# A change to a kernel

A Trainium2 kernel in raw Bass for eight cores. Each change is traced through the code before it is run; then its result is given, and at the end why.

## The inputs

From the reference program:

~~~python
D_MODEL = 1024
BATCH = 32
SEQ = 256
DEPTH = 1
DEC_BATCH = 8
DEC_SEQ = 4096
PAST_LEN = 512
GRID_W = 64
D_RNN = 1024
RNN_HEADS = 16
RNN_HEAD_DIM = D_RNN // RNN_HEADS
CONV_W = 4
CONV_LEFT = 2
LRU_C = 8.0
D_GMLP = 1024
GMLP_GROUPS = 8
GMLP_GROUP_DIM = D_GMLP // GMLP_GROUPS
CHUNK = 128
D_FF = 2816
N_MOD = 9
EPS = 1e-6
IN_COLS = 2 * D_RNN + 2 * D_GMLP + 2 * D_MODEL
IN_SPLITS = (D_RNN, 2 * D_RNN, 2 * D_RNN + D_GMLP, 2 * D_RNN + 2 * D_GMLP,
             2 * D_RNN + 2 * D_GMLP + D_MODEL)
kernel_name = "hybrid_rglru_gmlp_diffusion_step"
def setup_inputs(seed: int = 0) -> dict:
    key = jax.random.key(seed)
    ks = jax.random.split(key, 40)
    nrm = lambda k, shape, s: jax.random.normal(k, shape, jnp.float32) * s
    gain = lambda k, shape: 1.0 + 0.02 * jax.random.normal(k, shape, jnp.float32)
    L = DEPTH
    a0 = jax.random.uniform(ks[18], (L, 2, D_RNN), jnp.float32, 0.9, 0.999)
    return {
        "x_prompt": nrm(ks[0], (BATCH, SEQ, D_MODEL), 1.0),
        "x_sample": nrm(ks[1], (DEC_BATCH, DEC_SEQ, D_MODEL), 1.0),
        "state_rnn_fwd": nrm(ks[2], (DEC_BATCH, DEPTH, D_RNN), 1.0),
        "state_rnn_bwd": nrm(ks[3], (DEC_BATCH, DEPTH, D_RNN), 1.0),
        "c": nrm(ks[4], (DEC_BATCH, D_MODEL), 1.0),
        "c_ctx": nrm(ks[5], (D_MODEL,), 1.0),
        "w_mod": nrm(ks[6], (L, D_MODEL, N_MOD * D_MODEL), D_MODEL ** -0.5),
        "b_mod": nrm(ks[7], (L, N_MOD * D_MODEL), 0.02),
        "norm1": gain(ks[8], (L, D_MODEL)),
        "norm2": gain(ks[9], (L, D_MODEL)),
        "norm3": gain(ks[10], (L, D_MODEL)),
        "ff1_gate": nrm(ks[11], (L, D_MODEL, D_FF), D_MODEL ** -0.5),
        "ff1_up": nrm(ks[12], (L, D_MODEL, D_FF), D_MODEL ** -0.5),
        "ff1_down": nrm(ks[13], (L, D_FF, D_MODEL), D_FF ** -0.5),
        "w_in": nrm(ks[14], (L, D_MODEL, IN_COLS), D_MODEL ** -0.5),
        "conv_w": nrm(ks[15], (L, CONV_W, D_RNN), CONV_W ** -0.5),
        "conv_b": nrm(ks[16], (L, D_RNN), 0.02),
        "w_r": nrm(ks[17], (L, 2, RNN_HEADS, RNN_HEAD_DIM, RNN_HEAD_DIM), RNN_HEAD_DIM ** -0.5),
        "b_r": nrm(ks[19], (L, 2, D_RNN), 0.02),
        "w_i": nrm(ks[20], (L, 2, RNN_HEADS, RNN_HEAD_DIM, RNN_HEAD_DIM), RNN_HEAD_DIM ** -0.5),
        "b_i": nrm(ks[21], (L, 2, D_RNN), 0.02),
        "lam": jnp.log(a0 / (1.0 - a0)),
        "gmlp_norm": gain(ks[22], (L, D_GMLP)),
        "w_s": nrm(ks[23], (L, GMLP_GROUPS, CHUNK, CHUNK), CHUNK ** -0.5),
        "b_s": gain(ks[24], (L, GMLP_GROUPS, CHUNK)),
        "w_br": nrm(ks[25], (L, D_RNN, D_MODEL), D_RNN ** -0.5),
        "w_bg": nrm(ks[26], (L, D_GMLP, D_MODEL), D_GMLP ** -0.5),
        "w_out": nrm(ks[27], (L, D_MODEL, D_MODEL), D_MODEL ** -0.5),
        "ff2_gate": nrm(ks[28], (L, D_MODEL, D_FF), D_MODEL ** -0.5),
        "ff2_up": nrm(ks[29], (L, D_MODEL, D_FF), D_MODEL ** -0.5),
        "ff2_down": nrm(ks[30], (L, D_FF, D_MODEL), D_FF ** -0.5),
        "norm_f": gain(ks[31], (D_MODEL,)),
    }
~~~

## The kernel

This version passes the check below. Parts that the changes do not touch are left out, as marked.

~~~python
import contextlib
import math
import numpy as np
import concourse.bass as bass
import concourse.mybir as mybir
from concourse.bass_utils import run_bass_kernel_spmd
F32 = mybir.dt.float32
BF16 = mybir.dt.bfloat16
I32 = mybir.dt.int32
AF = mybir.ActivationFunctionType
ALU = mybir.AluOpType
D = 1024
DFF = 2816
NJ = DFF // 128
# ... lines 15 to 21 stand in the diff
R_CW, R_CB, R_BR, R_BI, R_LAM, R_SF, R_SB = 128, 160, 168, 184, 200, 216, 224
class Lazy:
    def __init__(self, vb, f):
        self.vb = vb
        self.f = f
    def get(self):
        return self.f(self.vb.b)
# ... lines 29 to 34 left out
def res(x):
    return x.get() if isinstance(x, Lazy) else x
class Prog:
    ENG = ("pe", "act", "dve", "pool", "sp")
# ... lines 39 to 46 left out
    def add(self, eng, emit, reads=(), writes=(), dma=False, dur=0.1, tbl=None, cost=0.0, vbs=()):
# ... lines 48 to 83 left out
        self.ops.append(dict(eng=eng, emit=emit, dma=dma, deps=deps, dur=dur, tbl=tbl, cost=cost, vbs=vbs, t=self.now, i=i,
                             grp=g, first=g is not None and self.first))
    def schedule(self, nbanks, lat, pe_lat, dma_lat, switch, bias):
# ... lines 87 to 108 left out
        def at(e, i):
# ... lines 110 to 127 left out
        while len(order) < n:
# ... lines 129 to 146 left out
            t0, e = best
# ... lines 148 to 166 left out
            dur = op["dur"]
# ... lines 168 to 183 left out
            if op["dma"]:
                st = max(end, dma_free)
# ... lines 186 to 210 left out
    def build(self, nc, stack, dma_ring):
# ... lines 212 to 227 left out
        for i, op in enumerate(ops):
# ... lines 229 to 231 left out
            for d in sorted(op["deps"], reverse=True):
# ... lines 233 to 243 left out
                waits.append(d)
# ... lines 245 to 302 left out
        def _(e):
            run("sp", e)
def build_nc():
    nc = bass.Bass("TRN2", target_bir_lowering=False)
    P = Prog()
    def din(name, shape):
        return nc.dram_tensor(name, list(shape), F32, kind="ExternalInput").ap()
    def dout(name, shape):
        return nc.dram_tensor(name, list(shape), F32, kind="ExternalOutput").ap()
    def dscr(name, shape, dt):
        return nc.dram_tensor(name, list(shape), dt, kind="Internal").ap()
# ... lines 314 to 321 left out
    stb_d = dout("stb", [128, 32])
    PIECES = {"mod": (18, 4096), "gu1": (11, 4096), "wd1": (8, 2816), "wx": (2, 4096), "wg": (2, 4096),
              "wv": (2, 4096), "wu": (2, 4096), "f1": (4, 4096), "f2": (4, 4096), "wo": (2, 4096),
              "gu2": (11, 4096), "wd2": (8, 2816)}
    WSRC = {k: din("w_" + k, [n, 128, m]) for k, (n, m) in PIECES.items()}
    WSCR = {k: dscr("s_" + k, [n, 128, m], BF16) for k, (n, m) in PIECES.items() if k != "mod"}
    XA = dscr("XA", [NT, 128, 4096], F32)
# ... lines 329 to 334 stand in the diff
    with contextlib.ExitStack() as top:
        INFO = {}
        cur = [16640]
        def al(name, shape, dt, at=None):
            n = int(np.prod(shape[1:])) * (2 if dt == BF16 else 4)
            off = cur[0] if at is None else at
            if at is None:
                cur[0] += (n + GR - 1) // GR * GR
            h = nc.alloc_sbuf_tensor_at(name, list(shape), dt, offset=off)
            INFO[h[:].name] = (off, 2 if dt == BF16 else 4)
            return h
        PS = top.enter_context(nc.psum_tensor("PS", [128, 8, 512], F32))
        psname = PS[:].name
        def keys(ap):
            if isinstance(ap, Lazy):
                return [("vb", ap.vb.i)]
            st = ap.ap
            row = st[0][0]
            lo = hi = ap.offset % row
            for step, n in st[1:]:
                d = step * (n - 1)
                if d < 0:
                    lo += d
                else:
                    hi += d
            base, sz = INFO[ap.name]
            return range((base + lo * sz) // GR, (base + hi * sz + sz - 1) // GR + 1)
        def ks(*aps):
            out = []
            for a in aps:
                if a is not None and not isinstance(a, (int, float)):
                    out.extend(keys(a))
            return out
        def vbs(*aps):
# ... lines 369 to 379 left out
        def bank(v):
            return Lazy(v, lambda b: PS[:, b, :])
        def bankc(v, lo, hi):
            return Lazy(v, lambda b: PS[:, b, lo:hi])
        def mm(out, pairs, rd, start=True, stop=True, claim=(), before=None):
            def emit(e):
# ... lines 386 to 394 left out
        def act(out, in_, func, bias=None, scale=None, accum=None, claim=()):
            def emit(e):
                kw = {}
                if bias is not None:
                    kw["bias"] = bias
                if scale is not None:
                    kw["scale"] = scale
                if accum is not None:
                    kw["accum_out"] = accum
                return e.activation(out=out, in_=res(in_), func=func, **kw)
            P.add("act", emit, ks(in_, bias, scale), ks(out, accum, *claim), dur=0.17 + 0.00085 * cols(out) + (0.1 if bias is not None else 0.0),
                  tbl=TSET[func], vbs=vbs(in_))
        def tt(eng, out, in0, in1, op):
            P.add(eng, lambda e: e.tensor_tensor(out=out, in0=res(in0), in1=res(in1), op=op), ks(in0, in1), ks(out),
                  dur=0.15 + 0.00104 * cols(out), vbs=vbs(in0, in1))
        def ts(eng, out, in0, s1, s2, op0, op1=None):
            if op1 is None:
                P.add(eng, lambda e: e.tensor_scalar(out=out, in0=res(in0), scalar1=s1, scalar2=None, op0=op0), ks(in0, s1), ks(out),
                      dur=0.15 + 0.0008 * cols(out), vbs=vbs(in0))
            else:
                P.add(eng, lambda e: e.tensor_scalar(out=out, in0=res(in0), scalar1=s1, scalar2=s2, op0=op0, op1=op1),
                      ks(in0, s1, s2), ks(out), dur=0.15 + 0.0008 * cols(out), vbs=vbs(in0))
        def stt(out, in0, scalar, in1, op0, op1):
            P.add("dve", lambda e: e.scalar_tensor_tensor(out=out, in0=res(in0), scalar=scalar, in1=res(in1), op0=op0, op1=op1),
                  ks(in0, scalar, in1), ks(out), dur=0.18 + 0.0011 * cols(out), vbs=vbs(in0, in1))
        def cp(eng, out, in_):
            P.add(eng, lambda e: e.tensor_copy(out=out, in_=res(in_)), ks(in_), ks(out), dur=0.12 + 0.0005 * cols(out), vbs=vbs(in_))
        def memset(eng, ap, val):
            P.add(eng, lambda e: e.memset(ap, val), (), ks(ap), dur=0.1 + 0.0005 * cols(ap))
        ISSUE = {"sp": 0.08, "act": 0.08, "pool": 0.9}
        def dcost(ap, scale):
            sz = 2 if ap.dtype == BF16 else 4
            n = 1
            for _, m in ap.ap:
                n *= m
# ... lines 430 to 436 stand in the diff
        XM = al("XM", [128, 8, 512], BF16)
        HM = al("HM", [128, 8, 512], BF16)
        YG = al("YG", [128, 8, 512], BF16)
        ZB = al("ZB", [128, 8, 512], BF16)
        SQ = al("SQ", [128, 8, 512], BF16)
        NW = 4
        WR = [al("WR%d" % i, [128, 4096], BF16) for i in range(NW)]
        off = lambda t: INFO[t[:].name][0]
        hoff = [cur[0], cur[0] + NJ * 1024]
        H = [al("H%d" % i, [128, NJ, 512], BF16) for i in range(2)]
        M2 = [al("M2%d" % i, [128, 8, 512], F32, at=hoff[i]) for i in range(2)]
        VN = [al("VN%d" % i, [128, 4, D], BF16, at=hoff[i]) for i in range(2)]
        UT = [al("UT%d" % i, [128, 512], F32, at=hoff[0] + 8192 + 2048 * i) for i in range(4)]
        soff = cur[0]
        cur[0] = soff + 25344
        class Pool:
            def __init__(self, tag, spec):
                self.r = {}
                for nm, (n, cols, dt, at) in spec.items():
                    sz = cols * (2 if dt == BF16 else 4)
                    self.r[nm] = [al("%s%s%d" % (tag, nm, i), [128, cols], dt, at=at + sz * i) for i in range(n)]
                self.i = {nm: 0 for nm in spec}
            def get(self, nm):
                i = self.i[nm]
                self.i[nm] = i + 1
                return self.r[nm][i % len(self.r[nm])]
        o = hoff[1]
        PF = Pool("F", {"TH": (8, 520, F32, o), "TI": (8, 520, F32, o + 16640), "BB": (3, 520, F32, o + 33280),
                        "XC": (3, 520, F32, o + 39520), "XCB": (2, 528, BF16, o + 45760), "HF": (3, 512, F32, o + 39520)})
        assert o + 47872 <= cur[0]
# ... lines 467 to 479 stand in the diff
        NTMP = 4
        TMP = [al("TMP%d" % i, [128, 512], F32) for i in range(NTMP)]
        BD = al("BD", [128, 2, 2, 8, 128], BF16)
        GVB = al("GVB", [128, D], F32)
        WST = al("WST", [128, 8, 128], BF16)
        BSH = al("BSH", [2, 8, 128], BF16)
# ... lines 486 to 494 left out
        ONES = al("ONES", [128, 128], BF16)
# ... lines 496 to 510 left out
        def temp():
            t = TMP[tcnt[0] % NTMP]
            tcnt[0] += 1
            return t
# ... lines 515 to 523 left out
        def piece(kind, idx, first=False):
# ... lines 525 to 543 left out
        def mod_group(i, slots=None, stage=None):
            b = nb()
            for h in range(2):
# ... lines 547 to 560 left out
                def emit(e, w=w, h=h):
# ... lines 562 to 577 left out
        def norm_sq(xg, hh):
            act(SQ[:, 4 * hh:4 * hh + 4, :], xg[:, 4 * hh:4 * hh + 4, :], AF.Square)
        def norm_mm():
            b = nb()
            mm(bank(b), [(ONES[:], SQ[:, m, :]) for m in range(8)], [SQ[:], ONES[:]])
            return b
        rcnt = [0]
        def norm_rs(b, rs):
            rcnt[0] += 1
            P.grp, P.first = ("R", rcnt[0]), True
            act(rs[:], bank(b), AF.Ln, bias=EPSC[:, 0:1], scale=1.0 / D)
            P.first = False
            act(rs[:], rs[:], AF.Exp, scale=-0.5)
            P.grp = None
        def norm_apply(t, xg, k, rs, out, m, tm=None):
            c_ = cond(t)
            tm = temp() if tm is None else tm
            stt(tm[:], xg[:, m, :], NS[:, c_, k, m:m + 1], rs[:], ALU.mult, ALU.mult)
            act(out[:, m, :], tm[:], AF.Identity, bias=sh_ap(c_, k, m))
        def pos_add(t, xg, m):
            if t >= 8:
                return
            v = xg[:, m, :].rearrange("p (a b) -> p a b", b=64)
            if m < 4:
                tv = TAB[:, m, 8 * t:8 * t + 8].unsqueeze(2).broadcast_to([128, 8, 64])
            else:
                tv = TAB[:, m - 4, :].unsqueeze(1).broadcast_to([128, 8, 64])
            tt("dve", v, v, tv, ALU.add)
        def ff_gu(which, tiles, first):
            hold = {}
            def step(j):
                if j % 2 == 0:
                    hold["w"] = piece("gu%d" % which, j // 2, first)
                w = hold["w"]
                jj = j % 2
                for (xm, h) in tiles:
                    bg = nb()
                    bu = nb()
                    wv = w[:].rearrange("p (a k n) -> p a k n", a=2, k=8)
                    sg = temp()
                    for (b, a) in ((bg, 0), (bu, 1)):
                        mm(bank(b), [(wv[:, a, kc, jj * 128:(jj + 1) * 128], xm[:, kc, :]) for kc in range(8)], [w[:], xm[:]],
                           claim=(sg[:],) if a == 0 else (), before=bg if a == 1 else None)
                    act(sg[:], bank(bg), AF.Silu)
                    tt("dve", h[:, j, :], sg[:], bank(bu), ALU.mult)
            return [(3.45 * len(tiles), lambda j=j: step(j)) for j in range(NJ)]
        def ff_d(which, tiles, first):
            def step(m):
                w = piece("wd%d" % which, m, first)
                for (t, xg, h) in tiles:
                    b = nb()
                    cut = NJ - 3 if m == 0 else NJ
                    mm(bank(b), [(w[:, j * 128:(j + 1) * 128], h[:, j, :]) for j in range(cut)],
                       [w[:, 0:2816], h[:, 0:cut, :]], stop=(cut == NJ))
                    if cut < NJ:
                        mm(bank(b), [(w[:, j * 128:(j + 1) * 128], h[:, j, :]) for j in range(cut, NJ)],
                           [w[:, 0:2816], h[:, cut:NJ, :]], start=False)
                    stt(xg[:, m, :], bank(b), GH[:, cond(t), 0 if which == 1 else 2, m:m + 1], xg[:, m, :], ALU.mult, ALU.add)
            return [(4.75 * len(tiles), lambda m=m: step(m)) for m in range(8)]
# ... lines 637 to 644 left out
        def wx_slice(pl, c, first):
            sl = pl.get("WX")
            i, q = c // 4, c % 4
            src = slice(q * 1024, (q + 1) * 1024)
            if first:
                ld("pool", sl[:], WSRC["wx"][i][:, src], cast=True)
                st("sp", WSCR["wx"][i][:, src], sl[:], [("W", "wx", i, q)])
            else:
                ld("sp", sl[:], WSCR["wx"][i][:, src], [("W", "wx", i, q)])
            return sl, 0
        def conv(pl, p, c, hm, w, o, jobs):
            b = nb()
            xc = pl.get("XC")
            xcb = pl.get("XCB")
            mm(bank(b), [(w[:, o + kc * 128:o + (kc + 1) * 128], hm[:, kc, :]) for kc in range(8)], [w[:, o:o + 1024], hm[:]],
               claim=(xc[:, 0:512],))
            W = width(p)
            tap = lambda k: vt(R_CW + 8 * k + c)
            if p < 8:
                act(xc[:, 0:512], bank(b), AF.Identity, bias=vt(R_CB + c), scale=tap(3))
                if p == 7:
                    ts("dve", xc[:, 512:513], bankc(b, 511, 512), tap(2), vt(R_CB + c), ALU.mult, ALU.add)
                for k in (2, 1, 0):
                    n0 = 3 - k
                    stt(xc[:, n0:512], bankc(b, 0, 512 - n0), tap(k), xc[:, n0:512], ALU.mult, ALU.add)
                    if p == 7 and k < 2:
                        stt(xc[:, 512:513], bankc(b, 510 + k - 1, 510 + k), tap(k), xc[:, 512:513], ALU.mult, ALU.add)
                    if p > 0:
                        stt(xc[:, 0:n0], XRC[:, c, k:3], tap(k), xc[:, 0:n0], ALU.mult, ALU.add)
                if p < 7:
                    cp("dve", XRC[:, c, 0:3], bankc(b, 509, 512))
            else:
                act(xc[:, 0:512], bank(b), AF.Identity, bias=vt(R_CB + c), scale=tap(2))
                x3 = xc[:, 0:512].rearrange("p (s l) -> p s l", l=256)
                for k, lo, hi in ((1, 1, 256), (0, 2, 256), (3, 0, 255)):
                    stt(x3[:, :, lo:hi], Lazy(b, lambda q, k=k, lo=lo, hi=hi: PS[:, q, :].rearrange("p (s l) -> p s l", l=256)[:, :, lo + k - 2:hi + k - 2]),
                        tap(k), x3[:, :, lo:hi], ALU.mult, ALU.add)
            act(xcb[:, 0:W], xc[:, 0:W], AF.Copy)
            jobs[(p, c)] = (xc, xcb)
        def gate(pl, p, c, d, xcv, jobs, s0=0, W=512):
            xc, xcb = xcv
            dc = 8 * d + c
            th = pl.get("TH")
            ti = pl.get("TI")
            spans = [(0, 512)] + ([(512, 513)] if W > 512 else [])
            for lo, hi in spans:
# ... lines 691 to 697 stand in the diff
            W = j["W"]
            stt(j["ti"][:, 0:W], j["ti"][:, 0:W], 1.0, j["xc"], ALU.add, ALU.mult)
        def ex1(pl, j, g):
            W, dc = j["W"], j["dc"]
            A = j["th"][:, 0:W]
            j["bb"] = pl.get("BB")
            P.grp, P.first = g, True
            act(A, A, AF.Exp, bias=L4[:, dc:dc + 1], scale=L4[:, dc:dc + 1], claim=(j["bb"][:, 0:W],))
            P.grp, P.first = None, False
            j["g"] = g
            stt(j["bb"][:, 0:W], A, 0.99999994, A, ALU.min, ALU.mult)
        def ex2(j):
            B = j["bb"][:, 0:j["W"]]
            P.grp = j["g"]
            act(B, B, AF.Ln, bias=ONEC[:, 0:1], scale=-1.0)
            P.grp = None
        def ex3(j):
            B = j["bb"][:, 0:j["W"]]
            P.grp = j["g"]
            act(B, B, AF.Exp, bias=LNH[:, 0:1], scale=0.5)
            P.grp = None
        def bx(j):
            W = j["W"]
            tt("dve", j["bb"][:, 0:W], j["bb"][:, 0:W], j["ti"][:, 0:W], ALU.mult)
        def scan(out, a, b, init):
            P.add("dve", lambda e: e.tensor_tensor_scan(out=out, data0=a, data1=b, initial=init, op0=ALU.mult, op1=ALU.add),
                  ks(a, b, init), ks(out), dur=0.2 + 0.0021 * cols(out))
        def scan_f(p, c, j):
            bb, A, W, h = j["bb"], j["th"], j["W"], j["ti"]
            if p < 8:
                s0 = 1 if p == 0 else 0
                init = vt(R_SF + c) if p == 0 else CAR[:, 0, c:c + 1]
                scan(h[:, s0:W], A[:, s0:W], bb[:, s0:W], init)
                if p < 7:
                    cp("dve", CAR[:, 0, c:c + 1], h[:, W - 1:W])
            else:
                for s_ in range(2):
                    q = slice(256 * s_, 256 * s_ + 256)
                    scan(h[:, q], A[:, q], bb[:, q], 0.0)
                cp("dve", STF[:, 2 * (p - 8):2 * (p - 8) + 2, c], h[:, 0:512].rearrange("p (s l) -> p s l", l=256)[:, :, 255])
        def scan_b(p, c, j):
            bb, A, h = j["bb"], j["th"], j["ti"]
            if p < 8:
                init = vt(R_SB + c) if p == 7 else CAR[:, 1, c:c + 1]
                scan(h[:, 0:512][:, ::-1], A[:, 0:512][:, ::-1], bb[:, 0:512][:, ::-1], init)
                if p > 0:
                    cp("dve", CAR[:, 1, c:c + 1], h[:, 0:1])
            else:
                for s_ in range(2):
                    q = slice(256 * s_, 256 * s_ + 256)
                    scan(h[:, q][:, ::-1], A[:, q][:, ::-1], bb[:, q][:, ::-1], 0.0)
                cp("dve", STB[:, 2 * (p - 8):2 * (p - 8) + 2, c], h[:, 0:512].rearrange("p (s l) -> p s l", l=256)[:, :, 0])
        def yr(c, jb, hf, g):
            bb = jb["ti"][:, 0:512]
            tt("dve", bb, bb, hf, ALU.add)
            tt("dve", g[:, c, :], g[:, c, :], bb, ALU.mult)
        clock = [0.0]
        def weave(main, sides):
# ... lines 756 to 758 left out
            t0 = clock[0]
# ... lines 760 to 773 left out
        tk8 = lambda t: t[:].rearrange("p a b -> p (a b)")
        def ld_x(t, xg, r=()):
            ld("sp", tk8(xg), xin[t], r)
        def st_xa(eng, t, xg):
            st(eng, XA[t], tk8(xg), [("XA", t)])
# ... lines 779 to 782 left out
        def ld_hm(t):
            ld("sp", tk8(HM), HMS[t], [("HM", t)])
        def norm_sides(t, k, xg, rs, out, tq0, tq1, tm, ta, da, own=True):
            r = [] if tq0 is None else [(tq0, lambda: norm_sq(xg, 0))]
            r += [(tq1, lambda: norm_sq(xg, 1)), (tm, lambda: norm_rs(norm_mm(), rs))]
            for m in range(8):
                r.append((ta + da * m, lambda m=m: norm_apply(t, xg, k, rs, out, m, SQT[m % 4] if own else None)))
            return r
        def final_sides(t, xg, rs, tq0, tq1, tm, ta, da):
            def yf(m):
                stt(xg[:, m, :], xg[:, m, :], VT[:, R_NF + m:R_NF + m + 1], rs[:], ALU.mult, ALU.mult)
            r = [(tq0, lambda: norm_sq(xg, 0)), (tq1, lambda: norm_sq(xg, 1)), (tm, lambda: norm_rs(norm_mm(), rs))]
            for m in range(8):
                r.append((ta + da * m, lambda m=m: yf(m)))
            for q in range(4 if t == 0 else 1):
                n = 2 if t == 0 else 8
                r.append((ta + da * (q * n + n - 0.5), lambda q=q, n=n: st("sp" if t == 0 else "pool", yout[t][:, q * n * 512:(q + 1) * n * 512],
                                                                           xg[:, q * n:(q + 1) * n, :].rearrange("p a b -> p (a b)"), [("Y", t, q)])))
            return r
        def TC(t, i, hm, yg, gg, xg):
            return dict(t=t, vn=VN[i], m2=M2[i], hm=hm, yg=yg, gg=gg, xg=xg)
        def gr_steps(Ts, first):
            held = {}
            def step(T, c):
                if c not in held:
                    held[c] = held[c + 1] = held[c + 2] = held[c + 3] = piece("wg", c // 4, first)
                w = held[c]
                o = (c % 4) * 1024
                b = nb()
# ... lines 812 to 818 stand in the diff
                if "w" not in held:
                    held["w"] = [piece("wv", 0, first), piece("wv", 1, first)]
                hm, vn = T["hm"], T["vn"]
                gvs = []
                r = 4 * (T["t"] % 2) + n
# ... lines 824 to 830 stand in the diff
                    act(vn[:, n, h * 512:(h + 1) * 512], gv[:], AF.Square, accum=SSV[:, 2 * r + h:2 * r + h + 1])
                    gvs.append(gv)
                tt("dve", RSV[:, r:r + 1], SSV[:, 2 * r:2 * r + 1], SSV[:, 2 * r + 1:2 * r + 2], ALU.add)
                ts("dve", RSV[:, r:r + 1], RSV[:, r:r + 1], 1.0 / D, EPS, ALU.mult, ALU.add)
                tt("pool", RSV[:, r:r + 1], RSV[:, r:r + 1], NEGH[:, 0:1], ALU.pow)
                for h in range(2):
                    stt(vn[:, n, h * 512:(h + 1) * 512], gvs[h][:], RSV[:, r:r + 1], GVB[:, h * 512:(h + 1) * 512], ALU.mult, ALU.mult)
            return [(3.5, lambda T=T, n=n: step(T, n)) for n in range(4) for T in Ts]
        def u_steps(Ts, first):
            held = {}
            gu = {}
            lag = 3 if len(Ts) == 1 else 1
            def um(T, g):
                if g % 4 == 0 and (g, "w") not in held:
                    held["w"] = piece("wu", g // 4, first)
                    held[(g, "w")] = 1
                w = held["w"]
                o = (g % 4) * 1024
# ... lines 849 to 854 stand in the diff
                b = nb()
                vn = T["vn"]
                def emit(e):
                    e.matmul(PS[:, b.b, :].rearrange("p (a b) -> p a b", b=128), lhsT=ONES[0:2, :],
                             rhs=BSH[0:2, g, :].unsqueeze(1).broadcast_to([2, 4, 128]), start=True, stop=False)
                    ins = None
                    for n in range(4):
# ... lines 862 to 868 stand in the diff
                    for T in Ts:
                        um(T, g)
                if 0 <= g - lag < 8:
                    for T in Ts:
                        mix(T, g - lag)
            return [(2.4 * len(Ts), lambda g=g: step(g)) for g in range(8 + lag)]
        def f_steps(loop, Ts, first):
            held = {}
            kind = "f1" if loop == 1 else "f2"
            def step(T, f):
                if f % 2 == 0 and f not in held:
                    held[f] = held[f + 1] = piece(kind, f // 2, first)
                w = held[f]
                hm, m2 = T["hm"], T["m2"]
# ... lines 883 to 885 left out
                ta = temp()
                mm(bank(bg), [(w[:, o + kc * 128:o + (kc + 1) * 128], hm[:, kc, :]) for kc in range(8)], [w[:], hm[:]], claim=(ta[:],))
                o += 1024
                src = T["yg"] if loop == 1 else T["gg"]
                mm(bank(bo), [(w[:, o + kc * 128:o + (kc + 1) * 128], src[:, kc, :]) for kc in range(8)], [w[:], src[:]], before=bg)
                act(ta[:], bank(bg), AF.Tanh, scale=0.5)
                if loop == 1:
                    stt(m2[:, f, :], ta[:], 1.0, bank(bo), ALU.add, ALU.mult)
                else:
                    m1 = temp()
# ... lines 896 to 898 left out
        def out_steps(Ts, first):
            held = {}
            def step(T, m):
                if m % 4 == 0 and m not in held:
                    held[m] = held[m + 1] = held[m + 2] = held[m + 3] = piece("wo", m // 4, first)
                w = held[m]
                xg = T["xg"]
                o = (m % 4) * 1024
                b = nb()
                mg = T["yg"]
                mm(bank(b), [(w[:, o + kc * 128:o + (kc + 1) * 128], mg[:, kc, :]) for kc in range(8)], [w[:], mg[:]])
                stt(xg[:, m, :], bank(b), GH[:, cond(T["t"]), 1, m:m + 1], xg[:, m, :], ALU.mult, ALU.add)
# ... lines 911 to 930 left out
        for nm, at in (("0", off(BD)), ("1", off(GVB)), ("2", soff + 16384), ("3", off(HM))):
            STQ.append(al("STQ" + nm, [128, 2048], F32, at=at))
        P.now = 6.0
# ... lines 934 to 966 left out
        for m in range(8):
            norm_apply(8, XG[0], 0, RS[0], XM, m)
        P.now = 6.0
        for m in range(8):
            norm_apply(9, XG[1], 0, RS[1], YG, m, SQT[m % 4])
        def bsh():
            ld("sp", GVB[0:1, :], bs_d[:, :])
            hi = BSH[0:1, :, :].rearrange("o g p -> o (g p)")
            cp("dve", hi, GVB[0:1, :])
            lo = TMP[0]
            lob = al("BSLO", [1, D], BF16, at=INFO[lo[:].name][0])
            tt("dve", lob[:], GVB[0:1, :], hi, ALU.subtract)
            st("sp", BSHS[0:1, :], hi, ["BSHS0"])
            st("sp", BSHS[1:2, :], lob[:], ["BSHS1"])
        def consts():
            ld("sp", BSH[:].rearrange("o g p -> o (g p)"), BSHS[:, :], ["BSHS0", "BSHS1"])
            ld("sp", GVB[:], gvb_d[:, :])
            ld("pool", WST[:].rearrange("p g q -> p (g q)"), wst_d[:, :])
            for d in range(2):
                ld("pool", BD[:, d].rearrange("p a c n -> p (a c n)"), bd_d[d])
        T8 = TC(8, 0, HM, YG, ZB, XG[1])
        T9 = TC(9, 1, XM, SQ, G9, XG[0])
        sides = [(60, lambda: ld_x(0, XGT, ks(H[1][:, 7, :]))),
                 (45, lambda: mod_group(2)), (100, lambda: mod_group(3)), (140, lambda: mod_group(4))]
# ... lines 991 to 1028 stand in the diff
        def c_e1(k):
            for j in jobs(k):
                ex1(PC, j, ("C", k))
        def c_e2(k):
            for j in jobs(k):
# ... lines 1034 to 1067 stand in the diff
        ld_xa(8, XG[1])
        main = f_steps(2, Ts, True) + out_steps(Ts, True)
# ... lines 1070 to 1095 stand in the diff
                        slot = held["w"] = WR[wcnt[0] % NW]
                        wcnt[0] += 1
                        ld("sp", slot[:], WSCR["wx"][c // 4], wx_keys(c // 4))
                    conv(PF, p, c, HM, held["w"], (c % 4) * 1024, J)
                    a, n, s0 = win(p)
                    st("pool", XCS[c][:, a:a + n], J[(p, c)][0][:, s0:s0 + n], [("XC", c, p)])
                def fscan(p, c):
                    j = J[(p, c, 0)]
                    bx(j)
                    scan_f(p, c, j)
                    a, n, s0 = win(p)
                    st("pool", HFS[c][:, a:a + n], j["ti"][:, s0:s0 + n], [("HF", c, p)])
                def fe1(p, c):
                    j = J[(p, c, 0)]
                    ex1(PF, j, (p, GF(p, c), 0 if (p, c, 1) not in J else 1))
                    ex2(j)
                    ex3(j)
                for c in range(8):
                    t0 = 19 + 5.6 * c
                    sides += [(t0, lambda p=p, c=c, held=held: fconv(p, c, held)),
                              (t0 + 7.9, lambda p=p, c=c: gate(PF, p, c, 0, J[(p, c)], J)),
                              (t0 + 12.9, lambda p=p, c=c: ix(J[(p, c, 0)])),
                              (77 + 4.5 * c, lambda p=p, c=c: fe1(p, c)), (82.5 + 4.5 * c, lambda p=p, c=c: fscan(p, c))]
            if A == 3:
                sides.append((40, lambda: mod_group(8)))
            if A < 7:
# ... lines 1122 to 1129 left out
        Ts = {t: TC(t, 0, HM, YG, ZB, XG[(7 - t) % 2]) for t in range(8)}
# ... lines 1131 to 1134 left out
        sides = norm_sides(7, 1, XG[1], RS[1], HM, None, 0.1, 7, 8, 1.4)
# ... lines 1136 to 1161 left out
        for c in range(8):
            t0 = 36 + 22 * c
# ... lines 1164 to 1173 left out
        HFB = {}
        def b_ldxc(p, c):
            xc = PF.get("XC")
            xcb = PF.get("XCB")
# ... lines 1178 to 1182 left out
        def b_ldhf(p, c):
            hf = HFB[c] = PF.get("HF")
# ... lines 1185 to 1188 left out
        def b_gate(p, c):
            xc, xcb = J[(p, c)]
# ... lines 1191 to 1202 left out
        for A in range(7, -1, -1):
            xg = Ts[A]["xg"]
            main = ff_gu(2, [(XM, H[0])], False) + ff_d(2, [(A, xg, H[0])], False)
            sides = final_sides(A, xg, RS[0], 100, 114, 118, 121, 2.4)
            if A >= 1:
                B = A - 1
                T = Ts[B]
                main += f_steps(1, [T], False) + f_steps(2, [T], False) + out_steps([T], False)
                for c in range(8):
                    t0 = 6 + 8.3 * c
# ... lines 1213 to 1226 left out
def make_in_maps(inputs):
# ... lines 1228 to 1244 left out
    def gu(wg, wu):
# ... lines 1246 to 1269 left out
    for kind, nm in enumerate(("w_r", "w_i")):
# ... lines 1271 to 1317 left out
~~~

## The check

Each version is built for the chip and then run in the instruction-level simulator with its race detector on. The run must end, and the outputs must be finite and agree with the reference within bounds. A version can fail by a data race, a semaphore race, a deadlock, NaN or inf, wrong values, a read of memory that it has not written, or a refusal by the build. The simulator fills memory that was never written with NaN and refuses most reads of bytes that still belong to an earlier tile.

## Change 1, to the kernel above

~~~diff
--- before.py
+++ after.py
@@ -15,7 +15,7 @@
 NT = 10
 EPS = 1e-6
 GR = 32
-DMABW = 270000.0
+DMABW = 320000.0
 SWITCH_BIAS = 6.0
 PE_LAT = 0.15
 R_C0, R_C1, R_BMOD, R_N1, R_N2, R_N3, R_NF = 0, 8, 16, 88, 96, 104, 112
@@ -329,6 +329,8 @@
     HMS = dscr("HMS", [NT, 128, 4096], BF16)
     XCS = dscr("XCS", [8, 128, 5120], F32)
     HFS = dscr("HFS", [8, 128, 5120], F32)
+    XC2 = dscr("XC2", [2, 8, 128, 512], F32)
+    HF2 = dscr("HF2", [2, 8, 128, 512], F32)
     XB = dscr("XB", [2, 128, 4096], F32)
     XM3 = dscr("XM3", [3, 128, 4096], BF16)
     BSHS = dscr("BSHS", [2, D], BF16)
@@ -430,7 +432,7 @@
             return n * sz * scale / DMABW
         def ld(eng, out, in_, r=(), cast=False):
             P.add(eng, lambda e: e.dma_start(out=out, in_=in_), list(r), ks(out), dma=True, dur=ISSUE[eng],
-                  cost=dcost(out, 2.6 if cast else 1.0))
+                  cost=dcost(out, 2.0 if cast else 1.0))
         def st(eng, out, in_, w=()):
             P.add(eng, lambda e: e.dma_start(out=out, in_=in_), ks(in_), list(w), dma=True, dur=ISSUE[eng], cost=dcost(in_, 1.0))
         XG = [al("XG%d" % i, [128, 8, 512], F32) for i in range(2)]
@@ -467,13 +469,13 @@
         sq = off(SQ)
         PD = Pool("D", {"TH": (4, 520, F32, soff), "TI": (4, 520, F32, soff + 8320), "BB": (3, 520, F32, soff + 16640),
                         "XC": (2, 520, F32, sq), "XCB": (2, 528, BF16, sq + 4160), "WX": (1, 1024, BF16, soff + 22912)})
-        x0, x1 = off(XG[0]), off(XG[1])
+        x0 = off(XG[0])
+        P0 = Pool("Z", {"TH": (6, 520, F32, o), "TI": (6, 520, F32, o + 12480), "BB": (3, 520, F32, o + 24960),
+                        "XC": (3, 520, F32, o + 31200), "XCB": (2, 528, BF16, o + 37440), "WX": (4, 1024, BF16, o + 39552)})
+        assert o + 47744 <= cur[0]
         PC = Pool("C", {"TH": (4, 520, F32, soff), "TI": (4, 520, F32, soff + 8320), "BB": (4, 520, F32, soff + 16640),
-                        "XC": (3, 520, F32, x0 + 8192), "XCB": (1, 528, BF16, x0 + 14432), "WX": (3, 1024, BF16, hoff[1] + 16384)})
-        PC.r["XC"].append(al("CXC3", [128, 520], F32, at=hoff[0] + 16384))
-        PC.r["WX"].append(al("CWX3", [128, 1024], BF16, at=hoff[0] + 18464))
-        PC.r["XCB"].append(al("CXCB1", [128, 528], BF16, at=hoff[0] + 20512))
-        PC.r["XCB"] += [al("CXCB%d" % (2 + i), [128, 528], BF16, at=x1 + 1056 * i) for i in range(2)]
+                        "XC": (3, 512, F32, hoff[0] + 16384), "HF": (8, 512, F32, off(XG[1])), "XCB": (4, 512, BF16, x0 + 8192)})
+        PC.r["XC"] += [al("CXC%d" % (3 + i), [128, 512], F32, at=(hoff[1] + 16384, x0 + 12288)[i // 3] + 2048 * (i % 3)) for i in range(5)]
         G9 = al("G9", [128, 8, 512], BF16, at=x0)
         XGT = al("XGT", [128, 8, 512], F32, at=soff)
         RS = [al("RS%d" % i, [128, 512], F32) for i in range(2)]
@@ -691,7 +693,7 @@
                 for kind, dst, hb in ((0, th, HBR), (1, ti, HBI)):
                     b = nb()
                     mm(bankc(b, 0, hi - lo), [(BD[:, d, kind, c, :], xcb[:, s0 + lo:s0 + hi])],
-                       [BD[:, d, kind, c, :], xcb[:, s0 + lo:s0 + hi]])
+                       [BD[:, d, kind, c, :], xcb[:, s0 + lo:s0 + hi]], claim=(dst[:, lo:hi],))
                     act(dst[:, lo:hi], bankc(b, 0, hi - lo), AF.Tanh, bias=hb[:, dc:dc + 1], scale=0.5)
             jobs[(p, c, d)] = dict(th=th, ti=ti, W=W, xc=xc[:, s0:s0 + W], dc=dc)
         def ix(j):
@@ -812,7 +814,8 @@
                 hm = T["hm"]
                 mm(bank(b), [(w[:, o + kc * 128:o + (kc + 1) * 128], hm[:, kc, :]) for kc in range(8)], [w[:], hm[:]])
                 act(T["gg"][:, c, :], bank(b), AF.Gelu_apprx_tanh)
-            return [(1.75, lambda T=T, c=c: step(T, c)) for T in Ts for c in range(8)]
+            return [(1.75, lambda T=T, c=c: step(T, c)) for c in range(8) for T in Ts]
+        vcnt = [-1]
         def v_steps(Ts, first):
             held = {}
             def step(T, n):
@@ -824,7 +827,8 @@
                 for h in range(2):
                     w = held["w"][h]
                     b = nb()
-                    gv = temp()
+                    vcnt[0] += 1
+                    gv = temp() if vcnt[0] % 4 < 2 else UT[vcnt[0] // 4 % 2 * 2 + vcnt[0] % 2]
                     mm(bank(b), [(hm[:, kc, n * 128:(n + 1) * 128], w[:, kc * 512:(kc + 1) * 512]) for kc in range(8)],
                        [hm[:], w[:]], claim=(gv[:],))
                     act(gv[:], bank(b), AF.Gelu_apprx_tanh)
@@ -849,6 +853,7 @@
                 b = nb()
                 hm = T["hm"]
                 t = gu[(T["t"], g)] = UT[(g * len(Ts) + Ts.index(T)) % 4]
+                gu[(T["t"], g, "b")] = b
                 mm(bank(b), [(w[:, o + kc * 128:o + (kc + 1) * 128], hm[:, kc, :]) for kc in range(8)], [w[:], hm[:]], claim=(t[:],))
                 act(t[:], bank(b), AF.Gelu_apprx_tanh)
             def mix(T, g):
@@ -862,7 +867,7 @@
                         ins = e.matmul(PS[:, b.b, n * 128:(n + 1) * 128], lhsT=vn[:, n, g * 128:(g + 1) * 128],
                                        rhs=WST[:, g, :], start=False, stop=(n == 3))
                     return ins
-                P.add("pe", emit, ks(ONES[:], BSH[:], WST[:], vn[:]), ks(bank(b)), dur=0.5, vbs=(b,))
+                P.add("pe", emit, ks(ONES[:], BSH[:], WST[:], vn[:]) + [("vo", gu[(T["t"], g, "b")].i)], ks(bank(b)), dur=0.5, vbs=(b,))
                 tt("dve", T["yg"][:, g, :], gu[(T["t"], g)][:], bank(b), ALU.mult)
             def step(g):
                 if g < 8:
@@ -991,38 +996,86 @@
         for m in range(8):
             sides.append((90 + 2 * m, lambda m=m: pos_add(0, XGT, m)))
         sides += norm_sides(0, 0, XGT, RS[0], ZB, 108, 112, 118, 122, 3)
-        sides.append((150, lambda: st("sp", XM3[2], tk8(ZB), [("XM3", 2)])))
         sides += [(205, lambda: norm_sq(XG[0], 0))]
         weave(ff_gu(1, [(XM, H[0]), (YG, H[1])], True) + ff_d(1, [(8, XG[0], H[0]), (9, XG[1], H[1])], True), sides)
         STQ.clear()
         bsh()
         consts()
-        norm_sq(XG[0], 1)
-        norm_rs(norm_mm(), RS[0])
+        J = {}
+        WXH = {}
+        TT = (8, 9)
+        HMX = {8: HM, 9: XM}
+        def n2(t, xg, hm):
+            rs = RS[t - 8]
+            if t == 9:
+                norm_sq(xg, 0)
+            norm_sq(xg, 1)
+            norm_rs(norm_mm(), rs)
+            for m in range(8):
+                norm_apply(t, xg, 1, rs, hm, m)
+            st_xa("sp", t, xg)
+        def z_front(c):
+            WXH[c] = wx_slice(P0, c, True)
+            for t in TT:
+                w, o = WXH[c]
+                conv(P0, t, c, HMX[t], w, o, J)
+                st("pool", XC2[t - 8, c], J[(t, c)][0][:, 0:512], [("XC2", t, c)])
+        def z_gates(c):
+            for t in TT:
+                gate(P0, t, c, 0, J[(t, c)], J)
+        def z_ix(c):
+            for t in TT:
+                ix(J[(t, c, 0)])
+        def z_e(c):
+            js = [J[(t, c, 0)] for t in TT]
+            for j in js:
+                ex1(P0, j, ("Z", c))
+            for j in js:
+                ex2(j)
+            for j in js:
+                ex3(j)
+        def z_scan(c):
+            for t in TT:
+                j = J[(t, c, 0)]
+                bx(j)
+                scan_f(t, c, j)
+                st("pool", HF2[t - 8, c], j["ti"][:, 0:512], [("HF2", t, c)])
+        def n1_sides(t, xg, tl, out=XM):
+            r = [(tl, lambda: ld_x(t, xg))]
+            for m in range(8):
+                r.append((50 + 1.4 * m, lambda m=m: pos_add(t, xg, m)))
+            r += norm_sides(t, 0, xg, RS[0], out, 62, 66, 70, 77, 2.2)
+            return r
+        sides = [(0.2, lambda: n2(8, XG[0], HM)), (6, lambda: n2(9, XG[1], XM)), (26, lambda: ld_x(0, XG[1]))]
         for m in range(8):
-            norm_apply(8, XG[0], 1, RS[0], HM, m)
-        st_xa("sp", 8, XG[0])
-        J = {}
-        def GF(p, c):
-            return c // 2
-        WXH = {}
-        def c_front(k):
-            T = (T8, T9)[k % 2]
-            for c in (2 * (k // 2), 2 * (k // 2) + 1):
-                if k % 2 == 0:
-                    WXH[c] = wx_slice(PC, c, True)
-                w, o = WXH[c]
-                conv(PC, T["t"], c, T["hm"], w, o, J)
+            sides.append((44 + 2 * m, lambda m=m: pos_add(0, XG[1], m)))
+        for c in range(8):
+            t0 = 17 + 11 * c
+            sides += [(t0, lambda c=c: z_front(c)), (t0 + 8, lambda c=c: z_gates(c)), (t0 + 13, lambda c=c: z_ix(c)),
+                      (t0 + 15, lambda c=c: z_e(c)), (t0 + 19, lambda c=c: z_scan(c))]
+        sides += n1_sides(1, XG[0], 24, YG)
+        sides += [(96, lambda: st("sp", XM3[2], tk8(YG), [("XM3", 2)]))]
+        sides += [(45, lambda: mod_group(5)), (85, lambda: mod_group(6))]
+        sides.append((101, lambda: norm_sq(XG[1], 0)))
+        weave(ff_gu(1, [(ZB, H[0])], False) + ff_d(1, [(0, XG[1], H[0])], False), sides)
         def kk(k):
             return 8 + k % 2, (2 * (k // 2), 2 * (k // 2) + 1)
+        def c_front(k):
+            t, cs = kk(k)
+            for c in cs:
+                xc = PC.get("XC")
+                xcb = PC.get("XCB")
+                ld("pool", xc[:], XC2[t - 8, c], [("XC2", t, c)])
+                J[(t, c)] = (xc, xcb)
         def c_gates(k):
             t, cs = kk(k)
-            for d in range(2):
-                for c in cs:
-                    gate(PC, t, c, d, J[(t, c)], J)
+            for c in cs:
+                xc, xcb = J[(t, c)]
+                act(xcb[:], xc[:], AF.Copy)
+                gate(PC, t, c, 1, J[(t, c)], J)
         def jobs(k):
             t, cs = kk(k)
-            return [J[(t, c, d)] for d in range(2) for c in cs]
+            return [J[(t, c, 1)] for c in cs]
         def c_ix(k):
             for j in jobs(k):
                 ix(j)
@@ -1034,34 +1087,28 @@
                 ex2(j)
             for j in jobs(k):
                 ex3(j)
+        CHF = {}
+        def c_hf(k):
+            t, cs = kk(k)
+            for c in cs:
+                hf = CHF[(t, c)] = PC.get("HF")
+                ld("pool", hf[:], HF2[t - 8, c], [("HF2", t, c)])
         def c_scan(k):
             t, cs = kk(k)
             for j in jobs(k):
                 bx(j)
             for c in cs:
-                scan_f(t, c, J[(t, c, 0)])
+                scan_b(t, c, J[(t, c, 1)])
             for c in cs:
-                scan_b(t, c, J[(t, c, 1)])
-        def c_yr(k):
-            t, cs = kk(k)
-            for c in cs:
-                yr(c, J[(t, c, 1)], J[(t, c, 0)]["ti"][:, 0:512], (T8, T9)[k % 2]["gg"])
-        def n9():
-            norm_sq(XG[1], 0)
-            norm_sq(XG[1], 1)
-            norm_rs(norm_mm(), RS[1])
-            for m in range(8):
-                norm_apply(9, XG[1], 1, RS[1], XM, m)
-            st_xa("sp", 9, XG[1])
-        sides = [(2, n9), (1, lambda: c_front(0)), (9, lambda: c_gates(0)), (13, lambda: c_ix(0))]
-        for c in range(8):
-            t0 = 17 + 22 * c
-            sides += [(t0, lambda c=c: c_e1(c)), (t0 + 3.5, lambda c=c: c_e2(c)), (t0 + 9, lambda c=c: c_scan(c)),
-                      (t0 + 12, lambda c=c: c_yr(c))]
-            if c < 7:
-                sides += [(t0 + 3, lambda c=c: c_front(c + 1)), (t0 + 13, lambda c=c: c_gates(c + 1)),
-                          (t0 + 18, lambda c=c: c_ix(c + 1))]
-        sides += [(100, lambda: mod_group(5)), (150, lambda: mod_group(6)), (180, lambda: mod_group(7))]
+                yr(c, J[(t, c, 1)], CHF[(t, c)][:], (T8, T9)[k % 2]["gg"])
+        sides = [(0.5, lambda: st_xa("pool", 0, XG[1]))]
+        sides += norm_sides(0, 1, XG[1], RS[0], YG, None, 0.1, 5, 6, 1.4, False)
+        sides += [(18, lambda: st("pool", HMS[0], tk8(YG), [("HM", 0)]))]
+        for k in range(8):
+            t0 = 4 + 17 * k
+            sides += [(t0 - 36, lambda k=k: c_front(k)), (t0, lambda k=k: c_gates(k)), (t0 + 4, lambda k=k: c_ix(k)),
+                      (t0 + 6, lambda k=k: c_e1(k)), (t0 + 9, lambda k=k: c_e2(k)), (t0 - 20, lambda k=k: c_hf(k)), (t0 + 14, lambda k=k: c_scan(k))]
+        sides += [(40, lambda: mod_group(7))]
         Ts = [T8, T9]
         main = gr_steps(Ts, True) + v_steps(Ts, True) + u_steps(Ts, True) + f_steps(1, Ts, True)
         weave(main, sides)
@@ -1070,26 +1117,23 @@
         sides = [(56.5, lambda: ld_xa(9, XG[0])), (56.6, lambda: ld("sp", tk8(XM), XM3[2], [("XM3", 2)]))]
         sides += [(72, lambda: st("pool", XB[0], tk8(XG[1]), [("XB", 0)]))]
         weave(main, sides)
-        def n1_sides(t, xg, tl):
-            r = [(tl, lambda: ld_x(t, xg))]
-            for m in range(8):
-                r.append((50 + 1.4 * m, lambda m=m: pos_add(t, xg, m)))
-            r += norm_sides(t, 0, xg, RS[0], XM, 62, 66, 70, 77, 2.2)
-            return r
-        for A in range(8):
+        def GF(p, c):
+            return c // 2
+        for A in range(1, 8):
             xg = XG[A % 2]
             xo = XG[1 - A % 2]
             p = A - 1
             main = ff_gu(1, [(XM, H[0])], False) + ff_d(1, [(A, xg, H[0])], False)
-            if A == 0:
-                sides = norm_sides(8, 2, XG[1], RS[0], HM, 0.1, 0.2, 4, 6, 1.2, False) + norm_sides(9, 2, XG[0], RS[1], ZB, 4.1, 4.2, 8, 16, 1.2)
-                sides += [(17, lambda: st("pool", XM3[0], tk8(HM), [("XM3", 0)])), (26, lambda: st("pool", XM3[1], tk8(ZB), [("XM3", 1)])), (0.1, lambda: st("pool", XB[1], tk8(XG[0]), [("XB", 1)])),
-                          (28, lambda: ld_x(0, XG[0]))]
+            if A == 1:
+                sides = norm_sides(8, 2, XG[1], RS[0], YG, 0.1, 0.2, 4, 6, 1.2, False) + norm_sides(9, 2, XG[0], RS[1], ZB, 4.1, 4.2, 8, 16, 1.2)
+                sides += [(17, lambda: st("pool", XM3[0], tk8(YG), [("XM3", 0)])), (26, lambda: st("pool", XM3[1], tk8(ZB), [("XM3", 1)])), (0.1, lambda: st("pool", XB[1], tk8(XG[0]), [("XB", 1)])),
+                          (0.05, lambda: ld_hm(0)), (28, lambda: ld_x(1, XG[1]))]
                 for m in range(8):
-                    sides.append((40 + 1.2 * m, lambda m=m: pos_add(0, XG[0], m)))
+                    sides.append((40 + 1.2 * m, lambda m=m: pos_add(1, XG[1], m)))
             else:
                 sides = norm_sides(p, 1, xo, RS[1], HM, None, 0.1, 5, 6, 1.4)
                 sides += [(0.2, lambda p=p, xo=xo: st_xa("pool", p, xo)), (18, lambda p=p: st_hm(p, HM))]
+            if A >= 1:
                 held = {}
                 def fconv(p, c, held):
                     if c % 4 == 0:
~~~

### Trace

1. Hunks in order.
   - `DMABW` and the cast factor 2.6 to 2.0: cost model only.
   - `XC2`, `HF2`: new DRAM scratch, [2,8,128,512] F32.
   - Pools: new `P0` at `o = hoff[1]`. `PC` gets XC slots at `hoff[0]+16384`, `hoff[1]+16384` and `x0+12288`, a new HF ring over `XG[1]`, and XCB at `x0+8192`.
   - `gate` gets a claim on `dst`; `gr_steps` swaps its loop order; `vcnt` puts half the `gv` tiles in `UT`; `mix` gets the read key `("vo", ...)`.
   - The main rewrite: `n2`, `z_front`..`z_scan`, a feed-forward of tile 0 woven with the forward recurrence of tiles 8 and 9, then `c_*` for the backward half.
   - The A loop starts at 1 and uses YG and `ld_hm(0)`.

2. Space of `P0`. Each H is 22·512·2 = 22528 bytes, so `soff = hoff[1]+22528` and the region ends 25344 bytes later, at `o+47872`. `P0`: TH 6·2080 = 12480, TI to 24960, BB 3·2080 to 31200, XC 3·2080 to 37440, XCB 2·1056 to 39552, WX 4·2048 to 47744. The assertion `o + 47744 <= cur[0]` holds by 128 bytes.

3. How ordering works here. `P.add` takes read and write keys at 32-byte grain from `ks`, and `build` turns `deps` into waits. An overlap of addresses is therefore ordered by the order of emission, whatever engine runs it. A reused slot gives a wait rather than a race, but a slot rewritten in emission order before its last reader is emitted silently hands that reader the new bytes. Rings must be checked against emission times. The body of `weave` is mostly omitted; its sides carry times, and the passing lists such as fconv at `t0`, gate at `t0 + 7.9`, ix at `t0 + 12.9` with period 5.6 are written to be merged in time order.

4. That passing list as a calibration. fconv(c+2) comes at 11.2, before ix(c) at 12.9, and fconv(c+3) at 16.8, after it. Three XC slots are live, and `PF` has three. The XCB ring of 2 also fits: fconv(c+2) at 11.2 follows gate(c) at 7.9. Time order is consistent with the ring sizes.

5. The new z chain, `t0 = 17 + 11 * c`: front t0, gates +8, ix +13, e +15, scan +19. Does each `P0` ring hold?
   - XCB, 2 slots, two taken per front: front(c+1) is at t0+11, after gates(c) at t0+8. It holds.
   - TH and TI, 6 slots, two per c: gates(c+1) is at t0+19 and gates(c+3), the first to reuse, at t0+41, after scan(c). It holds.
   - BB, 3 slots: z_e(c+1) is at t0+26, after scan(c) at t0+19. It holds.
   - WX, 4 slots, one per c: it holds.

6. XC, 3 slots, two taken per front. Trip c=0 at 17: (8,0) takes slot 0 and (9,0) slot 1. Trip c=1 at 28: (8,1) takes slot 2 and (9,1) takes slot 0. z_ix(0) is at 30. It runs `stt(j["ti"]..., 1.0, j["xc"], ALU.add, ALU.mult)` with `xc=xc[:, s0:s0 + W]` of slot 0, which since 28 belongs to (9,1).
   Middle trip c=2 at 39: (8,2) slot 1, (9,2) slot 2. That takes slot 2 from (8,1), whose ix is at 41. Trip c=3 at 50: slots 0 and 1, so (8,2) loses slot 1 before its ix at 52. Last: front(7) at 94 precedes ix(6) at 96; c=7 has no successor.

7. Could quantising to main steps rescue it? Steps of `ff_gu` cost 3.45. Times 28 and 30 lie in one interval (27.6 to 31.05), and list order inside it would put ix(0) first. For c=2, 50 and 52 straddle 51.75, so front(3) still precedes ix(2). Some channel is hit under either treatment. The scheduler cannot undo it, since ix carries a read dependency on the last writer of the slot emitted before it.

8. What the clobber does. The gated input of tile 8 for channel group c becomes gate(8,c) times the convolution of (9,c+1). `scan_f(8, c, j)` then writes `STF[:, 0:2, c]` and the stored `HF2[0, c]`. All values are finite and unrelated to the right ones, for up to seven of eight channel groups of the tile. The store to `XC2` inside z_front happens before the reuse and stays correct, so the backward half receives good data.

9. The claim in `gate`: it adds `dst` keys to the matmul, which then waits for earlier users of the TH or TI slot. Those were all emitted earlier, so no cycle appears from it. How the "vo" key is treated lies in omitted lines; the printed lines show no cycle there.

10. `UT` for `gv`: `vcnt % 4` of 2 or 3 gives UT index `vcnt//4%2*2 + vcnt%2`, within 0..3. `UT` starts at `hoff[0]+8192`, just past `VN[0]` of 8192 bytes, and ends at 16384. The new XC slots start at 16384 and end at 22528. No overlap with either.

11. The second weave. The `PC` HF ring is `off(XG[1])`, 2048 bytes per slot, so slot m is exactly `XG[1][:, m, :]`. c_hf(k) is at `t0 - 20`, with t0 = 4 + 17k: k=0 at -16, k=1 at 1, k=2 at 18. `XG[1]` holds tile 0 after its feed-forward. `st_xa("pool", 0, XG[1])` is at 0.5, and `norm_sides(0, 1, XG[1], ...)` takes norm_sq at 0.1 and the applies from 6 on, 1.4 apart. Does c_hf(0) come before those reads? By time, -16 precedes 0.5, so planes 0 and 1 would be overwritten with `HF2[0,0..1]` before the tile is stored. c_hf(1) at 1 overwrites planes 2 and 3 after the store but before norm_apply(m=2) at 8.8 reads plane 2. In time order this is a second clobber, also finite.

12. DRAM order and first writes: XC2 and HF2 loads carry the `("XC2", t, c)` and `("HF2", t, c)` keys of their stores, all emitted in the preceding weave. `XM3[2]` is stored from YG at 96, after the last norm_apply near 92.4, and loaded later under its key. The applies write bf16 YG planes in full. No unwritten read shows here.

13. Weighing. No race, deadlock or build refusal shows in the printed lines, and every misread byte was written by a real producer. The XC ring fault is fixed by emission order and does not depend on the schedule. The HF overlay on `XG[1]` adds to it. The remaining doubt is the omitted body of `weave`, which would have to emit sides in list order to save both. The forecast is a run that ends with finite outputs, with the forward state of the prompt tile in `STF` far from the reference.

Verdict before the run: it gives wrong values (chance of passing: 8 in 100).

### Result

The version read memory that it had not written, or went out of bounds.

~~~text
RuntimeError: Attempt to read data for sbuf tensor XG1_44 (id: 7) accessed memory that's potentially conflicting with
  - CHF0_146 (line 345, 
~~~

## Trying a fix

Step 11 found it: `CHF0` is `PC`'s HF slot 0, plane 0 of `XG[1]`, filled at -16. The reader of `XG1_44` is likely `st_xa` at 0.5; the message is cut. Both early loads must follow the last apply, at 15.8. Step 6's `XC` slip needs `z_ix` before the next `z_front`.

~~~diff
--- before.py
+++ after.py
@@ -1052,5 +1052,5 @@
         for c in range(8):
             t0 = 17 + 11 * c
-            sides += [(t0, lambda c=c: z_front(c)), (t0 + 8, lambda c=c: z_gates(c)), (t0 + 13, lambda c=c: z_ix(c)),
+            sides += [(t0, lambda c=c: z_front(c)), (t0 + 8, lambda c=c: z_gates(c)), (t0 + 10, lambda c=c: z_ix(c)),
                       (t0 + 15, lambda c=c: z_e(c)), (t0 + 19, lambda c=c: z_scan(c))]
         sides += n1_sides(1, XG[0], 24, YG)
@@ -1108,5 +1108,5 @@
             t0 = 4 + 17 * k
             sides += [(t0 - 36, lambda k=k: c_front(k)), (t0, lambda k=k: c_gates(k)), (t0 + 4, lambda k=k: c_ix(k)),
-                      (t0 + 6, lambda k=k: c_e1(k)), (t0 + 9, lambda k=k: c_e2(k)), (t0 - 20, lambda k=k: c_hf(k)), (t0 + 14, lambda k=k: c_scan(k))]
+                      (t0 + 6, lambda k=k: c_e1(k)), (t0 + 9, lambda k=k: c_e2(k)), (max(t0 - 20, 16 + 0.5 * k), lambda k=k: c_hf(k)), (t0 + 14, lambda k=k: c_scan(k))]
         sides += [(40, lambda: mod_group(7))]
         Ts = [T8, T9]
~~~

The first HF loads now come at 16, 16.5 and 18, after the last read of tile 0 at 15.8 and before `c_scan(0)` at 18. `z_ix(c)` at t0 + 10 precedes `z_front(c + 1)` at t0 + 11. No bytes are added. The risk is a second fault in left-out lines, such as the next tile's load into `XG[0]` at `A == 1` while tile 9 is still being normalised there until 24.4, or the order inside `weave`. Chance of passing: 72 in 100.

The patched version passed the check.

The pass confirms both moves together; neither was run alone, so the `XC` fault is unproven by a run, and the patched version was not run on a chip. The patch cures the overlay fault. It shortens the lead of `c_hf(0)` and `c_hf(1)`. "Both early loads must follow the last apply" is false: they take planes 0 to 3, whose last apply is at 10.2. The load at 18 is `c_hf(2)`, which the patch does not move; by its time it is due with `c_scan(0)` and not before it, and it need only precede `c_scan(2)` at 52. `st_xa` as reader and the risk at `A == 1` rested on left-out lines.

## Why change 1 failed

The check refuses most reads, through the old name, of bytes that another named tensor has taken; key tracking enforces whatever order is emitted. Before the change, the `PC` slots on `XG[1]` were first taken by `c_front(1)` at 20, after `n9` at 2. A slot reused under one name gives wrong values instead. By the code a chip would be harmed too: tile 0 would be saved and normalised with `HF2` rows in it (not run).

The trace in hindsight. Step 11 reached the cause. It went wrong in its close, "a second clobber, also finite", and step 13 built on that its forecast of "a run that ends with finite outputs". That every misread byte had a real producer did not make the read legal. It was assumed that any written byte reads without complaint. `CHF0` and `XG1` are separate `al` allocations over one address range, so the result was a refused read rather than wrong values. The `P0` XC slot of step 6 is rewritten under its own name, so it can only give wrong values, judged after the run has ended, and the run stopped earlier.

Step 6's ring count holds by the times: front(c+1) at t0+11 precedes ix(c) at t0+13. The patched version has ix(c) at t0+10 and so lacks that fault. The sums in steps 2, 5 and 10 recount correctly.

To carry over. When a ring is laid over a live buffer under a new name, compare the earliest emission time of its writers, negative offsets included, with the last reader, under the old name, of the bytes that each writer takes. With this checker, where the accesses are ordered, a clobber across names is refused at most reads, while reuse under one name with finite bytes is silent until the values are compared.
